# A change to a kernel

A Trainium2 kernel in Tile. Each change is traced through the code before it is run; then its result is given, and at the end why.

## The inputs

From the reference program:

~~~python
D_MODEL = 1024
BATCH = 1
SEQ = 256
DEPTH = 2
GRID_W = 64
CTX_LEN = 256
N_MIXERS = 2
N_ATTN_LAYERS = (DEPTH + N_MIXERS - 1) // N_MIXERS
N_RET_LAYERS = DEPTH // N_MIXERS
HEAD_DIM = 64
N_HEADS = D_MODEL // HEAD_DIM
N_KV_HEADS = N_HEADS // 4
GQA_GROUP = N_HEADS // N_KV_HEADS
WINDOW = 128
ATTN_BLOCK = 128
ATTN_PROJ = (N_HEADS + 2 * N_KV_HEADS) * HEAD_DIM
RET_HEADS = D_MODEL // 256
RET_QK_DIM = D_MODEL // RET_HEADS
RET_V_DIM = 2 * D_MODEL // RET_HEADS
RET_VWIDTH = 2 * D_MODEL
RET_CHUNK = 128
RET_PROJ = 2 * D_MODEL + 2 * RET_VWIDTH
D_FF = -(-8 * D_MODEL // (3 * 256)) * 256
ROPE_BASE = 10000.0
EPS = 1e-6
NEG_INF = -1e30
CHUNK = 64
WIN_CHUNKS = WINDOW // CHUNK
BAND = (WIN_CHUNKS + 1) * CHUNK
ATTN_WIDTH = D_MODEL // 2
N_Q_HEADS = ATTN_WIDTH // HEAD_DIM
N_KV_HEADS_2 = N_Q_HEADS // 4
KV_WIDTH = N_KV_HEADS_2 * HEAD_DIM
LRU_WIDTH = D_MODEL
LRU_BLOCKS = 16
LRU_BLOCK = LRU_WIDTH // LRU_BLOCKS
CONV_WIDTH = 4
LRU_C = 8.0
N_MEM = 256
def setup_inputs(seed=0):
    out = dict(first_inputs(seed))
    for name, value in second_inputs(seed + 1).items():
        if name != "x":
            out[name + "_2"] = value
    return out
def setup_inputs(seed=0):
    import zlib
    import numpy as np
    out = dict(_drawn_inputs(seed))
    spreads = {}
    factors = {'norm1_g': 6.348,
     'norm2_g': 5.336,
     'attn_q_norm': 8.0,
     'attn_k_norm': 8.0,
     'attn_sink': 8.0,
     'ret_gn_g': 8.0,
     'gate_bias_2': 3.754,
     'attn_sinks_2': 200.0,
     'lru_ba_2': 64.0,
     'lru_bx_2': 200.0,
     'mem_norm_2': 8.0,
     'ffn1_norm_2': 8.0,
     'w_attn_out_2': 12.498,
     'conv_w_2': 7.709,
     'conv_b_2': 64.0,
     'lru_wa_2': 8.0,
     'lru_wx_2': 24.435,
     'lru_lambda_2': 8.0,
     'ffn2_norm_2': 8.0,
     'w_lru_out_2': 2.852}
    for name, (base, spread) in spreads.items():
        noise = np.random.default_rng([zlib.crc32(name.encode()), seed]).standard_normal(out[name].shape)
        drawn = base * np.exp(spread * noise) if base else spread * noise
        out[name] = jnp.asarray(drawn.astype(out[name].dtype))
    for name, factor in factors.items():
        out[name] = (out[name] * factor).astype(out[name].dtype)
    return out
~~~

## The kernel

This version passes the check below. Parts that the changes do not touch are left out, as marked.

~~~python
from contextlib import ExitStack
import numpy as np
import concourse.bass as bass
import concourse.tile as tile
from concourse import mybir
F32 = mybir.dt.float32
F32R = mybir.dt.float32r
BF16 = mybir.dt.bfloat16
AF = mybir.ActivationFunctionType
ALU = mybir.AluOpType
AX = mybir.AxisListType
PSUM = bass.MemoryType.PSUM
D = 1024
KC = 8
T = 256
NF = 22
EPS = 1e-6
NEG = -1e30
HP = []
for _c in range(8):
    HP += [_c, _c + 4] if _c < 4 else [_c + 4, _c + 8]
HP2 = []
for _c in range(4):
    HP2 += [_c, _c + 4]
FFN_GROUPS = [2] + [1] * 20
MIX_EARLY_G = 4
LAG = 2
class _Vec:
    def __init__(self):
        self.n = 0
        self.at = {}
    def add(self, name, n):
        self.at[name] = (self.n, n)
        self.n += n
# ... lines 35 to 61 left out
VEC = _vec_table()
def _groups(n, gs):
    out, m = [], 0
    for g in gs:
        out.append(list(range(m, m + g)))
        m += g
    assert m == n, (m, n)
    return out
def _order_proj(nk, groups, m0=0):
    return [(k, m0 + m) for grp in groups for k in range(nk) for m in grp]
def _order_ffn(ms_groups):
    o = []
    for grp in ms_groups:
        for k in range(KC):
            for m in grp:
                o += [(k, m), (k, NF + m)]
    return o
G_QKV_K = [[0, 1]]
G_PAIR8 = [[0, 1], [2, 3], [4, 5], [6, 7]]
G_WO = [[0, 1], [2, 3], [4], [5, 6, 7]]
G_OUT = [[0, 1], [2, 3], [4, 5], [6], [7]]
G_RET_OUT = [[0, 1, 2, 3], [4, 5], [6], [7]]
G_DOWN = [[m] for m in range(8)]
G_DOWN_XC = [[m] for m in range(6)] + [[6, 7]]
G_FFN = _groups(NF, FFN_GROUPS + [1] * (NF - sum(FFN_GROUPS)))
G_FFN_H = [_groups(11, [2] + [1] * 9), [[m + 11 for m in g] for g in _groups(11, [1] * 11)]]
def _tiles(parts):
    sel = []
    for w, order in parts:
        k, m = w.shape
        t = w.reshape(k // 128, 128, m // 128, 128).transpose(0, 2, 1, 3)
        ks = np.array([a for a, _ in order])
        ms = np.array([b for _, b in order])
        sel.append(t[ks, ms])
    s = np.concatenate(sel)
    n = s.shape[0]
    assert n % 16 == 0, n
    return np.ascontiguousarray(s.reshape(n // 16, 16, 128, 128).transpose(0, 2, 1, 3)).reshape(n // 16, 128, 2048)
def _feat(v):
    v = np.asarray(v)
    return v.reshape(-1, 128).T
def _cols_by_heads(w, heads, hd):
    k = w.shape[0]
    return np.ascontiguousarray(w.reshape(k, -1, hd)[:, heads].reshape(k, -1))
def _rope_ang(n, head_dim):
    axis = head_dim // 2
    inv = (np.float32(10000.0) ** (-np.arange(0, axis, 2, dtype=np.float32) / np.float32(axis))).astype(np.float32)
    row = (np.arange(n) // 64).astype(np.float32)
    col = (np.arange(n) % 64).astype(np.float32)
    return row[:, None] * inv, col[:, None] * inv
# ... lines 112 to 146 left out
CONST = _const_tables()
CONST_COMMON = ["ident"]
CONST_A = ["cos0", "sin0", "rot", "sel", "wmask"]
CONST_R = ["cos1", "sin1", "rdist"]
CONST_M = ["alibi"]
def _const_pack(names):
    return np.ascontiguousarray(np.concatenate([CONST[n] for n in names], 1))
def _const_at(names):
    at, o = {}, 0
    for n in names:
        at[n] = (o, CONST[n].shape[1])
        o += CONST[n].shape[1]
    return at, o
# ... lines 160 to 175 left out
def _prepare(inp):
    f = {k: np.asarray(v) for k, v in inp.items()}
    a = {}
    def fm(x):
        return np.ascontiguousarray(x.T.reshape(KC, 128, T).transpose(1, 0, 2)).reshape(128, KC * T)
# ... lines 181 to 193 left out
    wo = f["attn_w_o"][0].reshape(16, 64, D)[HP].reshape(D, D)
    a["wo"] = _tiles([(wo, _order_proj(KC, G_WO))])
# ... lines 196 to 237 left out
    vec = {"c": _feat(f["c"][0]), "c_ctx": _feat(f["c_ctx"]), "final": _feat(f["final_norm_2"]),
           "gn": _feat(f["ret_gn_g"][0])}
    rep = lambda v: np.broadcast_to(np.asarray(v).reshape(1, -1), (128, np.asarray(v).size))
    vec["qgain"] = np.tile(f["attn_q_norm"][0], 2)[:, None]
    vec["kgain"] = np.tile(f["attn_k_norm"][0], 2)[:, None]
# ... lines 243 to 266 left out
class _Kernel:
    def __init__(self, tc, A, out, stop=None):
        self.tc, self.nc, self.A, self.out, self.stop = tc, tc.nc, A, out, stop
    def load(self, dst, src):
        self.nc.sync.dma_start(out=dst, in_=src)
    def load2(self, dst, src):
        self.nc.scalar.dma_start(out=dst, in_=src)
    def split(self, hi, lo, src):
        self.nc.scalar.copy(hi, src)
        self.nc.vector.tensor_tensor(out=lo, in0=src, in1=hi.bitcast(F32), op=ALU.subtract)
    def mm3(self, ps, w, x, start, stop):
        nc = self.nc
        nc.tensor.matmul(ps, lhsT=w[0], rhs=x[0], start=start, stop=False)
        nc.tensor.matmul(ps, lhsT=w[0], rhs=x[1], start=False, stop=False)
        nc.tensor.matmul(ps, lhsT=w[1], rhs=x[0], start=False, stop=stop)
    def v(self, name, i=None, n=1):
        o, w = VEC.at[name]
        if i is None:
            return self.vec[:, o:o + w]
        return self.vec[:, o + i:o + i + n]
    def pool(self, name, **kw):
        return self.tc.tile_pool(name=name, bufs=1, **kw)
    def stream(self, name, first=1):
        return _Stream(self, self.A[name], first)
    def pp(self):
        return self.p_pp.tile([128, 512], F32, name="pp", tag="pp")
    def pa(self):
        return self.p_pa.tile([128, 512], F32, name="pa", tag="pa")
    def rstd_rs(self, acc, inv_n, pool=None):
# ... lines 296 to 302 left out
        ms = self.p_sm.tile([128, 2], F32, name="ms")
        nc.vector.tensor_scalar(out=ms, in0=st[:, 0:4:2], scalar1=inv_n, scalar2=EPS, op0=ALU.mult, op1=ALU.add)
        rs = (pool or self.p_sm).tile([128, 2], F32, name="rs")
        nc.gpsimd.tensor_tensor(out=rs, in0=ms, in1=self.mhalf, op=ALU.pow)
        return rs
    def rstd_ps(self, rs):
        bp = self.pa()
        for t in range(2):
            self.nc.tensor.matmul(bp[:, 128 * t:128 * t + 128], lhsT=rs[:, t:t + 1].to_broadcast([128, 128]),
                                  rhs=self.ident, start=True, stop=True)
        return bp[:, 0:256]
    def rstd_bc(self, rs, pool=None):
        bc = (pool or self.p_sm).tile([128, 256], F32, name="bc", tag="bc")
        self.nc.scalar.copy(bc, self.rstd_ps(rs))
        return bc
    def rstd_steps(self, acc, inv_n, out):
        rs = self.rstd_rs(acc, inv_n)
        yield
        out.append(self.rstd_bc(rs))
        yield
    def sumsq(self, src, pool):
        acc = _Acc(self, pool, "acc", KC)
        for k in range(KC):
            acc.add(src[:, k])
        return acc
    def run(self):
        tc, nc, A = self.tc, self.nc, self.A
        with ExitStack() as es:
            P = lambda name, bufs, **kw: es.enter_context(tc.tile_pool(name=name, bufs=bufs, **kw))
# ... lines 332 to 339 left out
            self.vec = base.tile([128, VEC.n], F32, name="vec")
            self.load(self.vec, A["vec"])
            self.ident = base.tile([128, 128], F32, name="ident")
            self.load(self.ident, A["k_common"])
            self.ones = base.tile([128, 128], F32, name="ones")
            nc.vector.memset(self.ones, 1.0)
            self.mhalf = base.tile([128, 2], F32, name="mhalf")
            nc.vector.memset(self.mhalf, -0.5)
            self.eps = base.tile([128, 1], F32, name="eps")
            nc.vector.memset(self.eps, EPS)
            self.identb = base.tile([128, 128], BF16, name="identb")
            nc.vector.tensor_copy(self.identb, self.ident)
            self.X = base.tile([128, KC, T], F32, name="X")
            self.hh = base.tile([128, KC, 512], F32R, name="hh")
            self.hl = base.tile([128, KC, 512], F32R, name="hl_")
            self.kvd = [self.p_dram.tile([128, 2048], F32, name=f"kvd{l}") for l in range(2)]
            with ExitStack() as e1:
                self.p_b1 = e1.enter_context(tc.tile_pool(name="b1", bufs=1))
# ... lines 358 to 360 left out
    def dump(self, tiles):
        for i, t in enumerate(tiles):
            self.nc.sync.dma_start(out=self.out[:, 2048 * i:2048 * i + 2048], in_=t.rearrange("p k t -> p (k t)"))
    def ada_steps(self, l, groups, pool=None):
        nc = self.nc
        for g in groups:
            ps = self.pp()
            for k in range(KC):
                raw = (self.p_raw.tile([128, 2048], F32, name="raw", tag="raw") if pool is None else
                       pool.tile([128, 2048], F32, name="araw", tag="araw", bufs=3))
                self.load(raw, self.A["ada"][(l * 3 + g) * 8 + k])
                for q in range(4):
                    nc.tensor.matmul(ps[32 * q:32 * q + 32, :], lhsT=self.cact[:, k, :],
                                     rhs=raw[:, 512 * q:512 * q + 512], start=k == 0, stop=k == KC - 1)
                if k < KC - 1:
                    yield
            self.ada_done(l, g, ps, 2)
            yield
    def ada_steps_v(self, l, pool):
        nc = self.nc
        for g in range(3):
            n = 2 if g == 0 else 1
            acc = [pool.tile([128, 2048], F32, name="ada_acc", tag=f"ada_acc{s}") for s in range(n)]
            for k in range(KC):
                raw = self.p_raw.tile([128, 2048], F32, name="raw", tag="raw")
                self.load(raw, self.A["ada"][(l * 3 + g) * 8 + k])
                for s in range(n):
                    c = self.cact[:, k, s:s + 1]
                    if k == 0:
                        nc.scalar.activation(acc[s], raw, AF.Copy, scale=c)
                        continue
                    for h in range(2):
                        o = slice(1024 * h, 1024 * h + 1024)
                        nc.vector.scalar_tensor_tensor(out=acc[s][:, o], in0=raw[:, o], scalar=c, in1=acc[s][:, o],
                                                       op0=ALU.mult, op1=ALU.add)
                if k < KC - 1:
                    yield
            ps = self.pp()
            for s in range(n):
                for q in range(4):
                    nc.tensor.matmul(ps[32 * q:32 * q + 32, :], lhsT=self.units[:, s], rhs=acc[s][:, 512 * q:512 * q + 512],
                                     start=s == 0, stop=s == n - 1)
            self.ada_done(l, g, ps, n)
            yield
    def ada_done(self, l, g, ps, n):
        nc = self.nc
        tr = self.p_b1.tile([128, 512], F32, name="adatr")
        nc.vector.transpose(tr, ps)
        for s in range(n):
            nc.vector.tensor_add(self.ada[l][s][:, 16 * g:16 * g + 16], tr[:, s:512:32],
                                 self.v(f"ada_b{l}", 16 * g, 16))
    def modulated(self, k, hi, lo, src, bc, G, shift):
        nc = self.nc
        u = self.p_sm.tile([128, 256], F32, name="mu", tag="t256", bufs=5)
        if k % 3 == 2:
            nc.vector.tensor_scalar_mul(u, src, G)
        else:
            nc.scalar.activation(u, src, AF.Copy, scale=G)
        t = self.p_sm.tile([128, 256], F32, name="mt", tag="t256", bufs=5)
        nc.vector.tensor_mul(t, u, bc)
        nc.scalar.activation(hi, t, AF.Identity, bias=shift)
        nc.vector.scalar_tensor_tensor(out=lo, in0=t, scalar=shift, in1=hi.bitcast(F32), op0=ALU.add,
                                       op1=ALU.subtract)
    def gained(self, hi, lo, x, g):
        self.nc.scalar.activation(hi, x, AF.Copy, scale=g)
        self.nc.vector.scalar_tensor_tensor(out=lo, in0=x, scalar=g, in1=hi.bitcast(F32), op0=ALU.mult,
                                            op1=ALU.subtract)
    def gain(self, l, s, which, name):
        G = self.p_b1.tile([128, 8], F32, name=f"G{name}")
        self.nc.vector.scalar_tensor_tensor(
            out=G, in0=self.ada[l][s][:, 8 * which:8 * which + 8], scalar=1.0,
            in1=self.v(f"norm{1 if which == 1 else 2}_g{l}"), op0=ALU.add, op1=ALU.mult)
        return G
    def ada_p(self, l, s, which):
        return self.ada[l][s][:, 8 * which:8 * which + 8]
    def norm_mod(self, l, which, s, acc):
        rs = self.rstd_rs(acc, 1.0 / D)
        yield
        bc = self.rstd_ps(rs)
        G, sh = self.gain(l, s, 1 + 3 * which, f"{l}{s}{which}"), self.ada_p(l, s, 3 * which)
        src, o = (self.X, self.C)[s], slice(256 * s, 256 * s + 256)
        for k in range(KC):
            self.modulated(k, self.hh[:, k, o], self.hl[:, k, o], src[:, k], bc, G[:, k:k + 1], sh[:, k:k + 1])
        yield
    def hx(self, k):
        return self.hh[:, k, 0:256], self.hl[:, k, 0:256]
    def hxc(self, k):
        return self.hh[:, k], self.hl[:, k]
    def proj(self, ws, groups, nk, rhs, n, evac, each=None):
        per = 512 // n
        for gi, grp in enumerate(groups):
            nb = (len(grp) + per - 1) // per
            banks = [self.pp() for _ in range(nb)]
            ps = [banks[i // per][:, n * (i % per):n * (i % per) + n] for i in range(len(grp))]
            for k in range(nk):
                x = rhs(k)
                for i in range(len(grp)):
                    first = i % per == 0
                    last = i % per == per - 1 or i == len(grp) - 1
                    self.mm3(ps[i], ws.next(), x, k == 0 and first, k == nk - 1 and last)
                if each is not None:
                    each(gi, k)
            evac(grp, ps, banks)
    def proj_xc(self, ws, grp, nk, rhs, evac):
        tiles = [[ws.next() for _ in grp] for _ in range(nk)]
        for s in range(2):
            banks = [self.pp() for _ in range((len(grp) + 1) // 2)]
            ps = [banks[i // 2][:, 256 * (i % 2):256 * (i % 2) + 256] for i in range(len(grp))]
            for k in range(nk):
                x = tuple(v[:, 256 * s:256 * s + 256] for v in rhs(k))
                for i in range(len(grp)):
                    last = i % 2 == 1 or i == len(grp) - 1
                    self.mm3(ps[i], tiles[k][i], x, k == 0 and i % 2 == 0, k == nk - 1 and last)
            evac(s, grp, ps)
    def block1(self):
        nc, A = self.nc, self.A
        b1 = self.p_b1
        ec = ExitStack()
        self.p_c = ec.enter_context(self.pool("ctx", side="right"))
        self.C = self.p_c.tile([128, KC, T], F32, name="C")
        cact = self.cact = b1.tile([128, KC, 32], F32, name="cact")
        nc.vector.memset(cact, 0.0)
        nc.scalar.activation(cact[:, :, 0:1], self.v("c").unsqueeze(2), AF.Silu)
        nc.scalar.activation(cact[:, :, 1:2], self.v("c_ctx").unsqueeze(2), AF.Silu)
        self.units = b1.tile([128, 2, 32], F32, name="units")
        nc.vector.memset(self.units, 0.0)
        for s in range(2):
            nc.vector.memset(self.units[:, s, s:s + 1], 1.0)
        self.ada = [[b1.tile([128, 48], F32, name=f"ada{l}{s}") for s in range(2)] for l in range(2)]
        with self.pool("start") as pool:
            self.start(pool)
        with self.pool("att") as pool:
            self.attention0(pool)
        if self.stop == "attn":
            self.dump([self.X, self.C])
            return ec.close()
        for _ in self.norm_mod(0, 1, 0, self.acc_x):
            pass
        with self.pool("f0") as pool:
            self.ffn0(pool, self.ada_steps_v(1, pool), self.norm_mod(0, 1, 1, self.acc_c))
        if self.stop == "ffn0":
            self.dump([self.X, self.C])
            return ec.close()
        for _ in self.norm_mod(1, 0, 0, self.acc_x):
            pass
        norm_c = self.norm_mod(1, 0, 1, self.acc_c)
        with self.pool("ret") as pool, ExitStack() as ez:
            self.retention(pool, norm_c, ec, ez)
        if self.stop == "ret":
            return self.dump([self.X])
        for _ in self.norm_mod(1, 1, 0, self.acc_x):
            pass
        g2 = self.ada_p(1, 0, 5)
        ws = self.stream("ffn1")
        with self.pool("f1") as pool:
            self.ffn(pool, ws, None, lambda m: g2[:, m:m + 1], self.v("ffn1_norm0"))
        if self.stop == "ffn1":
            return self.dump([self.X])
    def start(self, pool):
        nc, A = self.nc, self.A
        M = pool.tile([128, KC, T], F32, name="M")
# ... lines 522 to 525 left out
        mhl = [pool.tile([128, KC, T], F32R, name=f"m{n}") for n in "hl"]
        kv = pool.tile([128, 2048], F32, name="kv")
        mk = [self.memkv(pool, M, *mhl, kv, l) for l in range(2)]
        for _ in range(2):
# ... lines 530 to 532 left out
        xn = pool.tile([128, KC, 512], F32, name="xn")
# ... lines 534 to 541 left out
        for _ in range(3):
            next(ada0)
            next(mk[1])
        for _ in ada0:
            pass
        G = [self.gain(0, s, 1, f"0{s}0") for s in range(2)]
        for _ in mk[1]:
            pass
        for k in range(KC):
            for s in range(2):
# ... lines 552 to 555 left out
                t = self.p_sm.tile([128, 256], F32, name="mt", tag="t256", bufs=5)
                nc.vector.tensor_scalar(out=t, in0=x, scalar1=g, scalar2=sh, op0=ALU.mult, op1=ALU.add)
                nc.vector.tensor_tensor(out=lo, in0=t, in1=hi.bitcast(F32), op=ALU.subtract)
    def memkv(self, pool, M, mh, ml, kv, l):
# ... lines 560 to 562 left out
        if l == 0:
            acc = self.sumsq(M, pool)
        ws = self.stream(f"memkv_{l}", 2 if l == 0 else 1)
        def norm(gi, k):
            if l == 0 and k == 4:
                self.rs_mem = self.rstd_rs(acc, 1.0 / D, pool)
            if l == 0 and k == 6:
                self.bc_mem = self.rstd_bc(self.rs_mem, pool)
        def ev(grp, ps, banks):
            o = 256 * grp[0]
            nc.vector.tensor_mul(kv[:, o:o + 512].rearrange("p (a q) -> p a q", a=2),
                                 banks[0].rearrange("p (a q) -> p a q", a=2),
                                 self.bc_mem.unsqueeze(1).to_broadcast([128, 2, 256]))
        for grp in ([0, 1], [2, 3]):
            self.proj(ws, [grp], KC, lambda k: (mh[:, k], ml[:, k]), 256, ev, norm if grp[0] == 0 else None)
            yield
        banks = [self.pp(), self.pp()]
# ... lines 580 to 592 left out
    def softmax_den(self, pool, nb, sums, sink, shape):
        nc = self.nc
        n = int(np.prod(shape))
        if sink is not None:
            v = lambda t: t.rearrange("p (a b) -> p a b", a=shape[0])
            e = pool.tile([128, n], F32, name="es", tag="es", bufs=2)
            nc.vector.tensor_tensor(out=v(e), in0=v(nb), in1=sink.unsqueeze(2).to_broadcast([128] + shape), op=ALU.add)
            nc.scalar.activation(e, e, AF.Exp)
            nc.vector.tensor_add(sums, sums, e)
        ri = pool.tile([128, n], F32, name="ri", tag="ri", bufs=2)
        nc.vector.reciprocal(ri, sums)
        return ri
    def attention0(self, pool):
        nc, A = self.nc, self.A
        at, nw = _const_at(CONST_A)
        ct = pool.tile([128, nw], F32, name="ctA")
        self.load2(ct, A["k_a"])
        cs = lambda n: ct[:, at[n][0]:at[n][0] + at[n][1]]
        maskb = pool.tile([128, 256], BF16, name="maskb")
        nc.vector.tensor_copy(maskb, cs("wmask"))
        nsink = pool.tile([128, 16], F32, name="nsink")
        nc.vector.tensor_scalar_mul(nsink, self.v("sink"), -1.0)
        ws = self.stream("qkv")
        kf = pool.tile([128, 2, 512], F32, name="kf", tag="PTx0")
        ks = pool.tile([128, 2, 2, 512], F32R, name="ks")
        kl = pool.tile([128, 2, 512], F32R, name="kl")
        halves = (slice(0, 64), slice(64, 128))
        qf = pool.tile([128, KC, 512], F32, name="qf")
        V = pool.tile([128, 4, 256], F32, name="V")
        ada = self.ada_steps(0, [1])
        ada_each = lambda gi, k: next(ada, None) if k % 4 == 2 else None
        def gained(ps, dst, gain):
            nc.scalar.activation(dst, ps, AF.Copy, scale=gain)
            sq = pool.tile([128, 512], F32, name="sq5", tag="sq5", bufs=2)
            nc.scalar.activation(sq, ps, AF.Square)
            return sq
        def rope(dst, src):
            rp = self.pa()
            nc.tensor.matmul(rp[:, 0:256], lhsT=cs("rot"), rhs=src, start=True, stop=True)
            t = pool.tile([128, 256], F32, name="rt", tag="rt", bufs=2)
            nc.vector.tensor_mul(t, rp[:, 0:256], cs("sin0"))
            nc.gpsimd.tensor_mul(dst, src, cs("cos0"))
            nc.gpsimd.tensor_add(dst, dst, t)
        def squares(stat, sq, c, last):
            for t in range(4):
                nc.tensor.matmul(stat[32 * t:32 * t + 32, 0:128], lhsT=cs("sel")[:, 32 * c:32 * c + 32],
                                 rhs=sq[:, 128 * t:128 * t + 128], start=c == 0, stop=c == last)
        def rstd(stat, n, name):
            stt = pool.tile([128, 128], F32, name="stt", tag="stt", bufs=1)
            nc.scalar.copy(stt, stat[:, 0:128])
            tp = self.pa()
            nc.tensor.transpose(tp[:, 0:128], stt, self.ident)
            rr = pool.tile([128, 4 * n], F32, name="rr", tag="rr", bufs=1)
            nc.scalar.activation(rr.rearrange("p (r t) -> p r t", t=4),
                                 tp[:, 0:128].rearrange("p (t r) -> p r t", t=4)[:, 0:n], AF.Sqrt, scale=1.0 / 64,
                                 bias=self.eps)
            rs = pool.tile([128, 4 * n], F32, name=name)
            nc.vector.reciprocal(rs, rr)
            return rs
        def ev_k(grp, ps, banks):
            stat = self.pa()
            gs = []
            for i, c in enumerate(grp):
                g = pool.tile([128, 512], F32, name="kg", tag="kg", bufs=2)
# ... lines 657 to 659 left out
            for i, c in enumerate(grp):
                g = gs[i]
                r = pool.tile([128, 256], F32, name="kr", tag="kr", bufs=2)
# ... lines 663 to 672 left out
                for j in range(2):
                    for h in range(2):
                        nc.scalar.copy(ks[halves[h], c, j], kf[halves[j], c])
                    nc.vector.tensor_tensor(out=kl[halves[j], c], in0=kf[halves[j], c],
                                            in1=ks[halves[j], c, j].bitcast(F32), op=ALU.subtract)
        self.proj(ws, G_QKV_K, KC, self.hxc, 512, ev_k, ada_each)
        stat = self.pa()
        def ev_q(grp, ps, banks):
            for i, c in enumerate(grp):
                g = pool.tile([128, 256], F32, name="qg", tag="kr", bufs=2)
                sq = pool.tile([128, 512], F32, name="sq5", tag="sq5", bufs=2)
                nc.scalar.activation(sq, ps[i], AF.Square)
                nc.scalar.activation(g, ps[i][:, 0:256], AF.Copy, scale=self.v("qgain"))
                nc.scalar.activation(qf[:, c, 256:512], ps[i][:, 256:512], AF.Copy, scale=self.v("qgain"))
                squares(stat, sq, c, KC - 1)
                rope(qf[:, c, 0:256], g)
        self.proj(ws, G_PAIR8, KC, self.hxc, 512, ev_q, ada_each)
        for _ in ada:
            pass
        rq = rstd(stat, 16, "rsq")
        rs8 = pool.tile([128, 16, 4], F32, name="rs8")
        nc.vector.tensor_scalar_mul(rs8.rearrange("p r t -> p (r t)"), rq, 0.125)
        rsn = pool.tile([128, 16, 4], F32, name="rsn")
        nc.vector.tensor_scalar_mul(rsn.rearrange("p r t -> p (r t)"), rq, -0.125)
        pair, live = {}, {}
        nk = (512, 512, 256)
        def head(c, u):
            kc = c // 4
            if u == 0:
                qs = [pool.tile([128, 512], F32R, name=f"qs{j}", tag=("sq5", "kg")[j], bufs=2) for j in range(2)]
# ... lines 703 to 706 left out
                nb, sums = (pool.tile([128, 2, 4], F32, name=n, tag=n, bufs=3) for n in ("nb", "sums"))
                pair[c] = dict(q=qs, nb=nb, sums=sums)
            qs = pair[c]["q"]
            banks = [self.pa(), self.pa()]
            n = nk[u]
            ts = (u,) if u < 2 else (2, 3)
            for i, t in enumerate(ts):
                q = slice(128 * t, 128 * t + 128)
# ... lines 715 to 725 left out
            p = pool.tile([128, 2, 512], F32, name="p", tag="p", bufs=3)
            mx = pool.tile([128, 2, w], F32, name="mx", tag="mx", bufs=4)
# ... lines 728 to 740 left out
        def tail(c, u):
            p = live.pop((c, u))
            for j in range(2):
                if u == 0:
                    pair[c]["x", j] = pool.tile([128, 4, 256], F32, name="PTx", tag=f"PTx{j}", bufs=1)
                if u == 2:
                    pair[c]["c", j] = pool.tile([128, 2, 256], F32, name="PTc", tag=f"PTc{j}", bufs=1)
                pt = self.pp()
                for i in range(4):
                    o = 128 * i if u < 2 else 256 * (i % 2) + 128 * (i // 2)
                    nc.tensor.transpose(pt[:, o:o + 128], p[:, j, 128 * i:128 * i + 128], self.ident)
                if u < 2:
                    dst, src = pair[c]["x", j][:, :, 128 * u:128 * u + 128], pt.rearrange("p (a q) -> p a q", q=128)
                else:
                    dst, src = pair[c]["c", j].rearrange("p a q -> p (a q)"), pt
                if j == 0:
                    nc.vector.tensor_copy(dst, src)
                else:
                    nc.scalar.copy(dst, src)
        def finish(c):
            pr = pair.pop(c)
            kc = c // 4
            f = lambda t: t.rearrange("p j t -> p (j t)")
            ri = self.softmax_den(pool, f(pr["nb"]), f(pr["sums"]), self.v("sink", 2 * c, 2), [2, 4])
            po, bp = self.pp(), self.pp()
# ... lines 766 to 781 left out
            o = pool.tile([128, 512], F32, name="of", tag="of", bufs=2)
# ... lines 783 to 785 left out
        def values():
            banks = [self.pp(), self.pp()]
            for k in range(KC):
                wh, wl = ws.next(2)
                for t in range(4):
                    ps = banks[t // 2][:, 256 * (t % 2):256 * (t % 2) + 256]
                    s = slice(128 * t, 128 * t + 128)
                    nc.tensor.matmul(ps, lhsT=self.hh[:, k, s], rhs=wh, start=k == 0 and t % 2 == 0, stop=False)
                    nc.tensor.matmul(ps, lhsT=self.hh[:, k, s], rhs=wl, start=False, stop=False)
                    nc.tensor.matmul(ps, lhsT=self.hl[:, k, s], rhs=wh, start=False, stop=k == KC - 1 and t % 2 == 1)
            for b in range(2):
                nc.scalar.copy(V[:, 2 * b:2 * b + 2].rearrange("p a d -> p (a d)"), banks[b])
# ... lines 798 to 807 left out
        g = [self.ada_p(0, s, 2) for s in range(2)]
        ada = self.ada_steps(0, [2])
        self.out_xc(self.stream("wo"), G_WO, KC, self.hxc, g, lambda gi, k: next(ada, None) if k % 3 == 2 else None)
        for _ in ada:
            pass
    def resid2(self, g, squares=True):
        def one(s, m, ps):
            dst, acc = ((self.X, self.acc_x), (self.C, self.acc_c))[s]
            self.nc.vector.scalar_tensor_tensor(out=dst[:, m], in0=ps, scalar=g[s][:, m:m + 1], in1=dst[:, m],
                                                op0=ALU.mult, op1=ALU.add)
            if squares:
                acc.add(dst[:, m])
        def ev(grp, ps, banks):
            for i, m in enumerate(grp):
                for s in range(2):
                    one(s, m, ps[i][:, 256 * s:256 * s + 256])
        def ev_xc(s, grp, ps):
            for i, m in enumerate(grp):
                one(s, m, ps[i])
        return ev, ev_xc
    def out_xc(self, ws, groups, nk, rhs, g, each=None):
        self.acc_x = _Acc(self, self.p_sm, "accx")
        self.acc_c = _Acc(self, self.p_c, "accc")
        ev, ev_xc = self.resid2(g)
        self.proj(ws, groups[:-1], nk, rhs, 512, ev, each)
        self.proj_xc(ws, groups[-1], nk, rhs, ev_xc)
    def ffn0(self, pool, ada1, norm_c):
        nc = self.nc
        ws = self.stream("ffn0")
        g = [self.ada_p(0, s, 5) for s in range(2)]
        for half in range(2):
            th = pool.tile([128, 11, 512], F32R, name="th", tag="th")
            tl = pool.tile([128, 11, 512], F32R, name="tl", tag="tl")
            for grp in G_FFN_H[half]:
                if len(grp) == 2:
                    tiles = [[ws.next() for _ in range(4)] for _ in range(KC)]
                    for s in range(2):
                        banks = [self.pp() for _ in grp]
                        for k in range(KC):
                            x = tuple(v[:, 256 * s:256 * s + 256] for v in self.hxc(k))
                            for i in range(4):
                                self.mm3(banks[i // 2][:, 256 * (i % 2):256 * (i % 2) + 256], tiles[k][i], x,
                                         k == 0 and i % 2 == 0, k == KC - 1 and i % 2 == 1)
                            if s == 0 and k in (2, 4):
                                next(norm_c)
                        for i, m in enumerate(grp):
                            m -= 11 * half
                            f = pool.tile([128, 256], F32, name="fs", tag="fs", bufs=2)
                            nc.scalar.activation(f, banks[i][:, 0:256], AF.Silu)
                            h = pool.tile([128, 256], F32, name="fh", tag="fh", bufs=2)
                            nc.vector.tensor_mul(h, f, banks[i][:, 256:512])
                            o = slice(256 * s, 256 * s + 256)
                            self.split(th[:, m, o], tl[:, m, o], h)
                    continue
                banks = [[self.pp(), self.pp()] for _ in grp]
                for k in range(KC):
                    x = self.hxc(k)
                    for i in range(len(grp)):
                        for u in range(2):
                            self.mm3(banks[i][u], ws.next(), x, k == 0, k == KC - 1)
                    if k == 2:
                        next(ada1, None)
                for i, m in enumerate(grp):
                    m -= 11 * half
                    s = pool.tile([128, 512], F32, name="fs", tag="fs", bufs=2)
                    nc.scalar.activation(s, banks[i][0], AF.Silu)
                    h = pool.tile([128, 512], F32, name="fh", tag="fh", bufs=2)
                    nc.vector.tensor_mul(h, s, banks[i][1])
                    self.split(th[:, m], tl[:, m], h)
            rhs = lambda k: (th[:, k], tl[:, k])
            if half == 0:
                self.proj(ws, G_DOWN, 11, rhs, 512, self.resid2(g, False)[0],
                          lambda gi, k: next(ada1, None) if k == 4 else None)
            else:
                self.out_xc(ws, G_DOWN_XC, 11, rhs, g)
        for _ in ada1:
            pass
    def ffn(self, pool, ws, acc, scal, next_g):
        nc = self.nc
        th = pool.tile([128, NF, 256], F32R, name="th", tag="th")
        tl = pool.tile([128, NF, 256], F32R, name="tl", tag="tl")
        norm, bc = None, []
        if acc is not None:
            norm = self.rstd_steps(acc, 1.0 / D, bc)
        for grp in G_FFN:
            banks = [self.pp() for _ in grp]
            for k in range(KC):
                x = self.hx(k)
                for i in range(len(grp)):
                    for u in range(2):
                        self.mm3(banks[i][:, 256 * u:256 * u + 256], ws.next(), x, k == 0 and u == 0,
                                 k == KC - 1 and u == 1)
                if norm is not None and grp is G_FFN[0] and k in (2, 4):
                    next(norm)
            for i, m in enumerate(grp):
                src = banks[i]
                if norm is not None:
                    src = pool.tile([128, 512], F32, name="fn", tag="fn", bufs=2)
                    nc.vector.tensor_mul(src.rearrange("p (a q) -> p a q", a=2), banks[i].rearrange("p (a q) -> p a q", a=2),
                                         bc[0].unsqueeze(1).to_broadcast([128, 2, 256]))
                s = pool.tile([128, 256], F32, name="fs", tag="fs", bufs=2)
                nc.scalar.activation(s, src[:, 0:256], AF.Silu)
                h = pool.tile([128, 256], F32, name="fh", tag="fh", bufs=2)
                nc.vector.tensor_mul(h, s, src[:, 256:512])
                self.split(th[:, m], tl[:, m], h)
        self.acc_x = _Acc(self, self.p_sm, "accx")
        self.proj(ws, G_DOWN, NF, lambda k: (th[:, k], tl[:, k]), 256, self.resid1(scal, next_g))
    def resid1(self, scal, next_g):
        nc = self.nc
        def ev(grp, ps, banks):
            for i, m in enumerate(grp):
                x = self.X[:, m]
                nc.vector.scalar_tensor_tensor(out=x, in0=ps[i], scalar=scal(m), in1=x, op0=ALU.mult, op1=ALU.add)
                if next_g is not None:
                    self.gained(*self.hx(m), x, next_g[:, m:m + 1])
                self.acc_x.add(x)
        return ev
    def log1p(self, pool, e, w, name):
        nc = self.nc
        t = [pool.tile([128, w], F32, name=f"{name}{i}") for i in range(4)]
# ... lines 928 to 938 left out
    def exp_neg_abs(self, pool, x, w, name):
        nc = self.nc
        a = pool.tile([128, w], F32, name=name)
        nc.scalar.activation(a, x, AF.Abs)
        nc.scalar.activation(a, a, AF.Exp, scale=-1.0)
        return a
    def retention(self, pool, norm_c, ec, ez):
        nc, A = self.nc, self.A
        at, nw = _const_at(CONST_R)
        ct = pool.tile([128, nw], F32, name="ctR")
        self.load2(ct, A["k_r"])
        cs = lambda n: ct[:, at[n][0]:at[n][0] + at[n][1]]
        cos2 = cs("cos1").unsqueeze(1).to_broadcast([128, 2, 256])
        sin2 = cs("sin1").unsqueeze(1).to_broadcast([128, 2, 256])
        B = cs("rdist")
        lg = pool.tile([128, 8], F32, name="lg")
        l1 = self.log1p(pool, self.exp_neg_abs(pool, self.v("decay"), 8, "dea"), 8, "dl")
        nc.vector.scalar_tensor_tensor(out=lg, in0=self.v("decay"), scalar=0.0, in1=l1, op0=ALU.min, op1=ALU.subtract)
        lgn = pool.tile([128, 8], F32, name="lgn")
        nc.vector.tensor_scalar_mul(lgn, lg, -1.0)
        lg256 = pool.tile([128, 8], F32, name="lg256")
        nc.vector.tensor_scalar_mul(lg256, lg, 256.0)
        ws = self.stream("ret")
        tmp = lambda w: pool.tile([128, w], F32, name="tmp", tag=f"tmp{w}", bufs=3 if w == 512 else 2)
        hd = [{} for _ in range(4)]
        def decay(h):
            Dm = hd[h]["D"] = pool.tile([128, 4, 256], F32, name="Dm", tag="Dm", bufs=1)
# ... lines 966 to 977 left out
        def queries(h, each):
            qh, ql = hd[h]["q"] = [pool.tile([128, 512], F32R, name="q" + n, tag="q" + n) for n in "hl"]
            def ev(grp, ps, banks):
                b = banks[0].rearrange("p (a q) -> p a q", a=2)
                t1, t2 = tmp(512), tmp(512)
                nc.vector.tensor_mul(t1.rearrange("p (a q) -> p a q", a=2), b, cos2)
                nc.vector.tensor_mul(t2.rearrange("p (a q) -> p a q", a=2), b, sin2)
                nc.vector.tensor_sub(t1[:, 0:256], t1[:, 0:256], t2[:, 256:512])
                nc.vector.tensor_add(t1[:, 256:512], t1[:, 256:512], t2[:, 0:256])
                self.split(qh, ql, t1)
            self.proj(ws, [[0, 1]], KC, self.hx, 256, ev, each)
        def keys(h, each):
            kh, kl = hd[h]["k"] = [pool.tile([128, 2, 512], F32R, name="k" + n, tag="k" + n) for n in "hl"]
            def ev(grp, ps, banks):
                t1, t2 = tmp(512), tmp(512)
                for i in range(2):
                    s = slice(256 * i, 256 * i + 256)
                    nc.vector.tensor_mul(t1[:, s], ps[i][:, 0:256], cs("cos1"))
                    nc.vector.tensor_mul(t2[:, s], ps[i][:, 0:256], cs("sin1"))
                    self.split(kh[:, i, 256:512], kl[:, i, 256:512], ps[i][:, 256:512])
                nc.vector.tensor_sub(t1[:, 0:256], t1[:, 0:256], t2[:, 256:512])
                nc.vector.tensor_add(t1[:, 256:512], t1[:, 256:512], t2[:, 0:256])
                for i in range(2):
                    s = slice(256 * i, 256 * i + 256)
                    self.split(kh[:, i, 0:256], kl[:, i, 0:256], t1[:, s])
            self.proj(ws, [[0, 1]], KC, self.hxc, 512, ev, each)
        def values(h):
            hd[h]["v"] = []
            for half in range(2):
                vh, vl = (pool.tile([128, 4, 256], F32R, name="v" + n, tag="v" + n, bufs=2) for n in "hl")
# ... lines 1008 to 1018 left out
                for b in range(2):
                    f = lambda v: v[:, 2 * b:2 * b + 2].rearrange("p a d -> p (a d)")
                    self.split(f(vh), f(vl), banks[b])
        def scores(h):
            (qh, ql), (kh, kl) = hd[h]["q"], hd[h]["k"]
            Ph, Pl = hd[h]["P"] = [pool.tile([128, 4, 256], F32R, name="P" + n, tag="P" + n) for n in "hl"]
            Df = hd[h]["D"].rearrange("p a q -> p (a q)")
            for kp in range(2):
# ... lines 1027 to 1035 left out
                nc.vector.scalar_tensor_tensor(out=p, in0=ps, scalar=1.0 / 16, in1=Df[:, 512 * kp:512 * kp + 512],
                                               op0=ALU.mult, op1=ALU.mult)
                f = lambda v: v[:, 2 * kp:2 * kp + 2].rearrange("p a q -> p (a q)")
                self.split(f(Ph), f(Pl), p)
        def gates(h):
            sg = hd[h]["g"] = pool.tile([128, 4, 256], F32, name="sg", tag="sg")
            def ev(grp, ps, banks):
                nc.scalar.activation(sg[:, grp[0]:grp[0] + 2].rearrange("p a q -> p (a q)"), banks[0], AF.Silu)
            self.proj(ws, [[0, 1], [2, 3]], KC, self.hx, 256, ev)
        def outputs(h):
            Ph, Pl = hd[h]["P"]
            O = pool.tile([128, 4, 256], F32, name="O", tag="O")
# ... lines 1048 to 1079 left out
        for h in range(4):
            if h == 0:
                decay(0)
                queries(0, lambda gi, k: next(norm_c) if k in (1, 3) else None)
                ec.close()
                pz = ez.enter_context(self.pool("retz", side="right"))
                zh, zl = (pz.tile([128, 16, 256], F32R, name="z" + n) for n in "hl")
                keys(0, None)
            else:
                queries(h, None)
                o = outputs(h - 1)
                next(o)
                decay(h)
                keys(h, lambda gi, k: next(o) if k in (2, 5, 7) else None)
            values(h)
            scores(h)
# ... lines 1096 to 1098 left out
        g1 = self.ada_p(1, 0, 2)
        self.acc_x = _Acc(self, self.p_sm, "accx")
        self.proj(self.stream("reto"), G_RET_OUT, 16, lambda k: (zh[:, k], zl[:, k]), 256,
                  self.resid1(lambda m: g1[:, m:m + 1], None), lambda gi, k: next(o) if gi == 0 and k in (2, 5, 7) else None)
    def block2(self):
        nc = self.nc
# ... lines 1105 to 1123 left out
    def mix(self, pool, l, acc):
        nc, A = self.nc, self.A
        tmp = lambda w, nm, bufs=1: pool.tile([128, w], F32, name=nm, tag=nm, bufs=bufs)
        com, es = pool, ExitStack()
        pool = es.enter_context(self.pool(f"mixe{l}"))
        al = pool.tile([128, 384], F32, name="al", tag="xc")
        self.load2(al, A["k_m"])
        alb = pool.tile([128, 384], BF16, name="alb")
        nc.vector.tensor_copy(alb, al)
        slopes = pool.tile([128, 8, 128], BF16, name="slopes")
# ... lines 1134 to 1138 left out
        for nm in ("lru_wa", "lru_wx"):
            w = pool.tile([128, 8, 128], F32, name=nm)
# ... lines 1141 to 1145 left out
        mk = pool.tile([128, 4, 256], F32, name="mk", tag="la")
        mv = pool.tile([128, 2, 512], F32, name="mv", tag="mul")
# ... lines 1148 to 1155 left out
        for nm, n in (("gate_bias", 24), ("lru_ba", 8), ("lru_bx", 8)):
            half[nm] = com.tile([128, n], F32, name="h" + nm)
            nc.vector.tensor_scalar_mul(half[nm], self.v(f"{nm}{l}"), 0.5)
        ws = self.stream(f"mix_{l}")
        kf = tmp(256, "kf")
        qf = pool.tile([128, 4, 256], F32, name="qf")
        vT = pool.tile([128, 256], F32, name="vT", tag="PT", bufs=3)
        V = pool.tile([128, 2, 128], F32, name="V")
        cq = pool.tile([128, 4, 256], F32, name="cq")
        Oa = [com.tile([128, 4, 256], F32R, name=f"Oa{i}") for i in range(2)]
        Om = [com.tile([128, 4, 256], F32R, name=f"Om{i}") for i in range(2)]
        gy = pool.tile([128, 8, 256], F32, name="gy")
        lru = (self.hh[:, :, 256:512], self.hl[:, :, 256:512])
        bcs = []
        norm = self.rstd_steps(acc, 1.0 / D, bcs)
        def scaled(dsts):
            def ev(grp, ps, banks):
                for i, m in enumerate(grp):
                    nc.vector.tensor_mul(dsts[m], ps[i], bcs[0])
            return ev
# ... lines 1176 to 1179 left out
        def exps(p, banks, nb, sums, scale, nsink):
            mx = pool.tile([128, len(banks)], F32, name="mx", tag="mx", bufs=4)
            for i, b in enumerate(banks):
                nc.vector.reduce_max(out=mx[:, i:i + 1], in_=b, axis=AX.X)
            if nsink is None:
                nc.vector.tensor_scalar(out=nb, in0=mx, scalar1=-scale, scalar2=None, op0=ALU.mult)
            else:
                nc.vector.scalar_tensor_tensor(out=nb, in0=mx, scalar=-scale, in1=nsink, op0=ALU.mult, op1=ALU.min)
            for i, b in enumerate(banks):
                nc.scalar.activation(p[i], b, AF.Exp, scale=scale, bias=nb[:, i:i + 1], accum_out=sums[:, i:i + 1])
        def stats(n):
            return [pool.tile([128, n], F32, name=nm, tag=nm, bufs=4) for nm in ("nb", "sums")]
        def normal(dst, po, ri, w):
            bp = self.pa()
            for t in range(2):
                for j in range(128 // w):
                    i = t * (128 // w) + j
                    nc.tensor.matmul(bp[w * j:w * j + w, 128 * t:128 * t + 128],
                                     lhsT=ri[:, i:i + 1].to_broadcast([128, w]), rhs=self.ident,
                                     start=t == 0, stop=t == 1)
            o = pool.tile([128, 256], F32, name="of", tag="of", bufs=2)
            nc.scalar.copy(o, bp[:, 0:256])
            nc.vector.tensor_mul(o, po, o)
            self.split(*dst, o)
        def mem_job(h):
# ... lines 1205 to 1208 left out
            p = pool.tile([128, 2, 256], F32, name="p", tag="p", bufs=2)
# ... lines 1210 to 1217 left out
            PM = pool.tile([128, 2, 256], F32, name="PM", tag="PT", bufs=3)
# ... lines 1219 to 1226 left out
        def win_job(c):
            cols = (slice(0, 128), slice(128, 384))
            nb, sums = stats(4)
            p = pool.tile([128, 2, 384], F32, name="p", tag="p", bufs=2)
# ... lines 1231 to 1245 left out
            PT = []
            for j in range(2):
# ... lines 1248 to 1251 left out
                PT.append(pool.tile([128, 512], F32, name="PT", tag="PT", bufs=3))
                nc.scalar.copy(PT[j][:, 0:384], pt[:, 0:384])
            yield
            e = pool.tile([128, 4], F32, name="es", tag="es", bufs=2)
# ... lines 1256 to 1260 left out
            ri = pool.tile([128, 4], F32, name="ri", tag="ri", bufs=2)
# ... lines 1262 to 1273 left out
        def advance(*new):
            for g in new:
                next(g)
            running[:] = [g for g in running if next(g, self) is not self] + list(new)
# ... lines 1278 to 1291 left out
        def ev_yr(grp, ps, banks):
            for i, m in enumerate(grp):
                m -= 10
                y, u = (pool.tile([128, 256], F32, name=n, tag=n, bufs=2) for n in ("y", "yu"))
                nc.vector.tensor_mul(y, ps[i], bcs[0])
                nc.scalar.activation(u, y, AF.Square)
                nc.vector.tensor_scalar(out=u, in0=u, scalar1=0.044715, scalar2=1.0, op0=ALU.mult, op1=ALU.add)
                nc.vector.tensor_mul(u, u, y)
                nc.scalar.activation(u, u, AF.Tanh, scale=float(np.sqrt(2.0 / np.pi)))
                nc.vector.scalar_tensor_tensor(out=gy[:, m], in0=u, scalar=1.0, in1=y, op0=ALU.add, op1=ALU.mult)
# ... lines 1302 to 1306 left out
        def ev_xr(grp, ps, banks):
            for i, m in enumerate(grp):
                m -= 18
                xp = pool.tile([128, 259], F32, name="xp", tag="xp", bufs=2)
                nc.vector.memset(xp[:, 0:3], 0.0)
                nc.vector.tensor_mul(xp[:, 3:259], ps[i], bcs[0])
                if m % 4 == 0:
                    xcs[m // 4] = pool.tile([128, 4, 256], F32, name="xc", tag="xc")
# ... lines 1315 to 1319 left out
        def lru_group(q):
            xc = xcs[q]
            a = pool.tile([128, 4, 256], F32, name="la", tag="la")
            ti = pool.tile([128, 4, 256], F32, name="ti", tag="ti")
            mu = pool.tile([128, 4, 256], F32, name="mul", tag="mul")
# ... lines 1325 to 1349 left out
        def gates(m):
            for b in range(3):
                bank = self.pp()
                for k in range(KC):
                    self.mm3(bank[:, 0:256], ws.next(), self.hx(k), k == 0, k == KC - 1)
                g = com.tile([128, 256], F32, name="g", tag="g", bufs=3 * MIX_EARLY_G + 2)
                nc.vector.tensor_mul(g, bank[:, 0:256], bcs[0])
                nc.scalar.activation(g, g, AF.Tanh, scale=0.5, bias=half["gate_bias"][:, 8 * b + m:8 * b + m + 1])
                gt[b, m] = g
# ... lines 1359 to 1368 left out
        mgh = pool.tile([128, 8, 256], F32R, name="mgh")
        mgl = pool.tile([128, 8, 256], F32R, name="mgl")
# ... lines 1371 to 1386 left out
        self.acc_x = _Acc(self, self.p_sm, "accx")
# ... lines 1388 to 1390 left out
class _Acc:
    def __init__(self, kern, pool, name, n=KC):
        self.k, self.n, self.i = kern, n, 0
        self.parts = [pool.tile([128, 256], F32, name=name, tag=name, bufs=1)]
    def add(self, x):
        nc = self.k.nc
        if self.i == 0:
            nc.scalar.activation(self.parts[0], x, AF.Square)
        else:
            sq = self.k.p_sm.tile([128, 256], F32, name="sq", tag="t256", bufs=5)
            nc.scalar.activation(sq, x, AF.Square)
            nc.vector.tensor_add(self.parts[0], self.parts[0], sq)
        self.i += 1
class _Stream:
    def __init__(self, kern, ap, first):
        self.k, self.ap, self.i, self.first = kern, ap, 0, first
    def next(self, n=1):
        k = self.k
        b, j = divmod(self.i, 8)
        assert j + n <= 8
        if j == 0:
            if b % 2 == 0:
                self.raw = k.p_raw.tile([128, 2048], F32, name="raw", tag="raw")
                pieces = self.first if b == 0 else 1
                for i in range(pieces):
                    c = slice(2048 * i // pieces, 2048 * (i + 1) // pieces)
                    k.load(self.raw[:, c], self.ap[b // 2][:, c])
            self.hi = k.p_hl.tile([128, 1024], F32R, name="whi", tag="whi")
            self.lo = k.p_hl.tile([128, 1024], F32R, name="wlo", tag="wlo")
            o = 1024 * (b % 2)
            k.split(self.hi, self.lo, self.raw[:, o:o + 1024])
        self.i += n
        s = slice(128 * j, 128 * j + 128 * n)
        return self.hi[:, s], self.lo[:, s]
def build(tc, names, aps, out, stop=None):
    _Kernel(tc, dict(zip(names, aps)), out, stop).run()
def kernel(**inputs):
# ... lines 1428 to 1431 left out
    aps = [nc.dram_tensor(f"in_{n}", x.shape, mybir.dt.from_np(x.dtype), kind="ExternalInput").ap()
           for n, x in a.items()]
    out = nc.dram_tensor("out_0", (128, 2048), F32, kind="ExternalOutput").ap()
# ... lines 1435 to 1440 left out
~~~

## The check

Each version is built for the chip and then run in the instruction-level simulator with its race detector on. The run must end, and the outputs must be finite and agree with the reference within bounds. A version can fail by a data race, a semaphore race, a deadlock, NaN or inf, wrong values, a read of memory that it has not written, or a refusal by the build. The simulator fills memory that was never written with NaN and refuses most reads of bytes that still belong to an earlier tile. Tile gives a tile its slot at its first write; tiles of one tag take their slots in the order in which the code first writes them, while other ready work may be reordered; a deadlock over slots is found when the kernel is built.

## Change 1, to the kernel above

~~~diff
--- before.py
+++ after.py
@@ -461,7 +461,7 @@
                 if each is not None:
                     each(gi, k)
             evac(grp, ps, banks)
-    def proj_xc(self, ws, grp, nk, rhs, evac):
+    def proj_xc(self, ws, grp, nk, rhs, evac, each):
         tiles = [[ws.next() for _ in grp] for _ in range(nk)]
         for s in range(2):
             banks = [self.pp() for _ in range((len(grp) + 1) // 2)]
@@ -471,6 +471,8 @@
                 for i in range(len(grp)):
                     last = i % 2 == 1 or i == len(grp) - 1
                     self.mm3(ps[i], tiles[k][i], x, k == 0 and i % 2 == 0, k == nk - 1 and last)
+                if s == 1:
+                    each(k)
             evac(s, grp, ps)
     def block1(self):
         nc, A = self.nc, self.A
@@ -494,15 +496,11 @@
         if self.stop == "attn":
             self.dump([self.X, self.C])
             return ec.close()
-        for _ in self.norm_mod(0, 1, 0, self.acc_x):
-            pass
         with self.pool("f0") as pool:
             self.ffn0(pool, self.ada_steps_v(1, pool), self.norm_mod(0, 1, 1, self.acc_c))
         if self.stop == "ffn0":
             self.dump([self.X, self.C])
             return ec.close()
-        for _ in self.norm_mod(1, 0, 0, self.acc_x):
-            pass
         norm_c = self.norm_mod(1, 0, 1, self.acc_c)
         with self.pool("ret") as pool, ExitStack() as ez:
             self.retention(pool, norm_c, ec, ez)
@@ -807,7 +805,8 @@
                 tail(*units[i - LAG])
         g = [self.ada_p(0, s, 2) for s in range(2)]
         ada = self.ada_steps(0, [2])
-        self.out_xc(self.stream("wo"), G_WO, KC, self.hxc, g, lambda gi, k: next(ada, None) if k % 3 == 2 else None)
+        self.out_xc(self.stream("wo"), G_WO, KC, self.hxc, g, (0, 1),
+                    lambda gi, k: next(ada, None) if k % 3 == 2 else None)
         for _ in ada:
             pass
     def resid2(self, g, squares=True):
@@ -825,12 +824,13 @@
             for i, m in enumerate(grp):
                 one(s, m, ps[i])
         return ev, ev_xc
-    def out_xc(self, ws, groups, nk, rhs, g, each=None):
+    def out_xc(self, ws, groups, nk, rhs, g, norm, each=None):
         self.acc_x = _Acc(self, self.p_sm, "accx")
         self.acc_c = _Acc(self, self.p_c, "accc")
         ev, ev_xc = self.resid2(g)
         self.proj(ws, groups[:-1], nk, rhs, 512, ev, each)
-        self.proj_xc(ws, groups[-1], nk, rhs, ev_xc)
+        norm = self.norm_mod(*norm, 0, self.acc_x)
+        self.proj_xc(ws, groups[-1], nk, rhs, ev_xc, lambda k: next(norm) if k in (nk // 3, nk * 2 // 3) else None)
     def ffn0(self, pool, ada1, norm_c):
         nc = self.nc
         ws = self.stream("ffn0")
@@ -879,7 +879,7 @@
                 self.proj(ws, G_DOWN, 11, rhs, 512, self.resid2(g, False)[0],
                           lambda gi, k: next(ada1, None) if k == 4 else None)
             else:
-                self.out_xc(ws, G_DOWN_XC, 11, rhs, g)
+                self.out_xc(ws, G_DOWN_XC, 11, rhs, g, (1, 0))
         for _ in ada1:
             pass
     def ffn(self, pool, ws, acc, scal, next_g):
~~~

### Trace

1. The hunks, in the diff's order.
 - `proj_xc` gains a parameter `each`.
 - Inside `proj_xc`, the pass `s == 1` now calls `each(k)` after the matmuls of every k.
 - `block1` loses two loops: the drain of `norm_mod(0, 1, 0, self.acc_x)` before `ffn0`, and the drain of `norm_mod(1, 0, 0, self.acc_x)` before retention. Both wrote `hh`/`hl` columns 0:256 and a `G` tile in `p_b1`.
 - `attention0` passes `(0, 1)` to `out_xc`, with the old ada lambda still last.
 - `out_xc` takes `norm`, builds the generator after `proj`, and steps it at k = nk//3 and nk*2//3.
 - `ffn0` passes `(1, 0)`.
 - Touched: `hh`, `hl`, `X`, `acc_x`, `ada[l][0]`, tags t256/ms/rs, and two tiles of `pa`.

2. Call plumbing. `out_xc(self, ws, groups, nk, rhs, g, norm, each=None)` receives `(0, 1)` and the lambda from `attention0`, and `(1, 0)` with `each=None` from `ffn0`. Both printed `out_xc` callers supply `norm`, and `proj_xc` is called only from `out_xc`. The tuple is unpacked by `norm_mod(*norm, 0, self.acc_x)`, giving `norm_mod(0, 1, 0, acc_x)` and `norm_mod(1, 0, 0, acc_x)`, the same arguments as the removed loops. Arguments agree.

3. How many times is the generator stepped? For nk = 8 the hits are k = 8//3 = 2 and 16//3 = 5. For nk = 11 they are 11//3 = 3 and 22//3 = 7. The guard `if s == 1` limits this to one pass, so there are two `next` calls. `norm_mod` has two `yield`s, and the second comes after the eight `modulated` calls. Two calls therefore run all the instructions, and no StopIteration is raised.

4. Is the statistic complete at the first step? `acc_x` needs eight `add` calls. For wo, `proj` covers m = 0..4 (`G_WO[:-1]` = [0,1],[2,3],[4]), and its `ev` calls `one` for both s. `proj_xc` does m = 5,6,7. The s = 0 pass ends in `evac(0, grp, ps)`, which adds X[:,5..7] before the s = 1 pass starts. At s = 1, k = 2 all eight parts are in. For the down projection, `G_DOWN_XC` gives m = 0..5 in `proj` and 6,7 in `proj_xc`, likewise finished at the end of s = 0. X itself is not written in the s = 1 pass, since `one(1, ...)` writes C.

5. Does writing `hh[:, :, 0:256]` collide with matmuls still reading it? In wo the rhs is `hxc`, and the s = 1 pass takes `v[:, 256:512]`. The s = 0 pass reads 0:256 earlier in program order, and Tile orders that write after those reads. k = 6,7 of s = 1 read only 256:512, which `modulated` with o = slice(0, 256) leaves alone. For the down projection the rhs is `th`/`tl`, and the `hh` readers of the up projection come earlier. No stale operand here.

6. Slots. The PSUM bank from `self.pa()` in `rstd_ps` is taken in the second step and read by the eight `tensor_mul(t, u, bc)` of that same step, with no yield between. The banks of `proj_xc` come from `pp`, a different tag. The t256 tiles are used and released inside `modulated` and `_Acc.add`. `rs` is consumed in the next step, with no other printed `rs` allocation from `p_sm` between, as `one(1, ...)` runs after k = 7. Nothing circular is visible.

7. The parameters the second step reads. For (l, which, s) = (0, 1, 0): `G, sh = self.gain(l, s, 1 + 3 * which, ...), self.ada_p(l, s, 3 * which)`. That is gain index 4 and shift index 3. `gain` reads `self.ada[l][s][:, 8 * which:8 * which + 8]` with which = 4, columns 32:40. The shift reads columns 24:32.
 Writer: `ada_done` writes `self.ada[l][s][:, 16 * g:16 * g + 16]`. Columns 24:32 belong to g = 1, drained in `attention0` by `for _ in ada` before the heads. Columns 32:48 belong to g = 2, from `ada = self.ada_steps(0, [2])`, created just before `out_xc`. Is g = 2 done by the second norm step?

8. Count the steps of `ada_steps(0, [2])`. It yields after k = 0..6 (`if k < KC - 1: yield`), so calls 1 to 7 cover k = 0..6. Call 8 runs k = 7 and then `self.ada_done(l, g, ps, 2)`. Eight calls are needed.
 Who calls it? The lambda `next(ada, None) if k % 3 == 2` is handed to `self.proj(ws, groups[:-1], ...)` only. k runs 0..7, so the hits are 2 and 5, two per group. `groups[:-1]` has three groups, giving six calls. After `proj`, ada has done k = 0..5 and stands at its sixth yield.
 In `proj_xc` the callback is the norm lambda, which never touches `ada`. The remaining two calls come from `for _ in ada: pass`, after `out_xc` has returned.

9. Following that forward. In the s = 1 pass at k = 5, `gain(0, 0, 4, "010")` issues a VectorE `scalar_tensor_tensor` whose in0 is `ada[0][0][:, 32:40]`. At that point in program order no instruction has written those columns: `ada_done(0, 2, ...)` is traced later, so Tile sees it as a write after this read and orders it behind. The tile itself holds only columns 0:32.
 Could another printed writer have filled 32:40? `self.ada` is created with `b1.tile([128, 48], ...)` and no memset. `start` is partly left out, including how `ada0` is built; the separate generators for groups 1 and 2 in `attention0` leave it group 0, though its line is unseen. In the version before the change, the norm ran after `for _ in ada: pass`, so the removed loop carried that ordering.
 The operand is therefore memory that was never written, on every schedule. Its NaN fill would pass through `G` into `u`, `t`, `hh` and the whole ffn0 if the read itself were not reported.

10. The second site, for completeness. `norm_mod(1, 0, 0)` reads gain index 1 (columns 8:16) and shift index 0 (0:8) of `ada[1][0]`, group 0 of `ada_steps_v(1, pool)`. That generator needs 8 calls per group. Before the last `out_xc` it gets 9 in half 0 (the two-wide group `continue`s past the call), 8 from `G_DOWN` at k == 4, and 11 in half 1, which is 28. All 24 steps are over, so this site has its data.

11. Retention's `norm_c = self.norm_mod(1, 0, 1, self.acc_c)` writes columns 256:512 and names its gain `G101`. The moved call for X has the name `G100` and columns 0:256. The two do not meet.

12. Weighing. Argument passing, accumulator completeness, the `hh` halves, and the second call hold. The fault is the early read of `ada[0][0][:, 32:40]`, with six of eight ada steps taken. It is certain, not schedule-dependent, and it comes before any consequence in values. The forecast is a failure by a read of never-written memory; a NaN report is the same fault seen one instruction later.

Verdict before the run: it reads memory that it has not written, or goes out of bounds (chance of passing: 3 in 100).

### Result

The version read memory that it had not written, or went out of bounds.

~~~text
RuntimeError: Attempt to read data for sbuf tensor ada00_107 (id: 18) accessed memory that's uninitialized
~~~

## Trying a fix

Steps 7 to 9 found this fault: `ada00_107` is `ada[0][0]`, whose columns 32:40 `gain` reads after six of eight `ada` calls. The repair can supply two more before `proj_xc`; `k % 3 == 1` gives nine. Step 10 clears the other site.

~~~diff
--- before.py
+++ after.py
@@ -807,5 +807,5 @@
         ada = self.ada_steps(0, [2])
         self.out_xc(self.stream("wo"), G_WO, KC, self.hxc, g, (0, 1),
-                    lambda gi, k: next(ada, None) if k % 3 == 2 else None)
+                    lambda gi, k: next(ada, None) if k % 3 == 1 else None)
         for _ in ada:
             pass
~~~

The hits become k = 1, 4 and 7 in three groups, nine calls. The eighth, at k = 4 of group [4], runs `ada_done`, so the gain's columns are written before the norm starts; the ninth returns None. The `ada` bank is released earlier than before. Left over are the unseen buffer counts of `raw` and `pa` and any fault that the first read hid, which weigh little. Chance of passing: 90 in 100.

The patched version passed the check.

The run confirms that taking all eight `ada` steps before `proj_xc` removes the unwritten read; the patched version was not run on a chip. The patch cures the fault: `ada_done` is now traced ahead of the `gain` that reads its columns. It gives up nothing of the change, though all eight steps now fall within `proj`, and `for _ in ada` finds nothing left to do. The second site needed no mending.

## Why change 1 failed

The rule is that a value must be written before it is read in the traced order; it comes from the message and the code. Tile orders the accesses as they are traced, so a write traced after the read can only be placed behind it. Before the change, `norm_mod(0, 1, 0, self.acc_x)` ran in `block1` after `for _ in ada`. A chip would be harmed: the scale would be built from whatever SBUF held (not run).

The trace in hindsight. Step 8 decided it, and the numbers of step 10 recount to 28 against 24. Two names in the trace are false. Step 9 wrote `gain(0, 0, 4, "010")`; the code's `f"{l}{s}{which}"` gives "001", while "010" is the name `start` uses for s = 1. Step 11 said the gain of `norm_c` is `G101`; with l = 1, s = 1, which = 0 it is `G110`, still distinct from `G100`. Neither touches the finding. Step 9's doubt about the left-out part of `start` is settled by the message together with the passing run: taking the group 2 steps earlier was enough, so nothing earlier had filled all of those columns.

To carry over. When a consumer is moved ahead of the loop that drains a generator, count the generator's steps taken by then against the step that writes each column the consumer reads.
